# A change to a kernel

A Trainium2 kernel in Tile. Each change is traced through the code before it is run; then its result is given, and at the end why.

## The inputs

From the reference program:

~~~python
D_MODEL = 2048
BATCH = 1
SEQ = 256
DEPTH = 1
HEAD_DIM = 128
SB_HEADS = 8
DSA_HEADS = 8
IDX_HEADS = 16
IDX_DIM = 64
TOPK_MAX = 256
D_FF = 5632
CONV_WIDTH = 3
Q_BLOCK = 128
ROPE_THETA = 10000.0
NORM_EPS = 1e-6
N_MOD = 6
SB_WIDTH = SB_HEADS * HEAD_DIM
DSA_WIDTH = DSA_HEADS * HEAD_DIM
IDX_Q_WIDTH = IDX_HEADS * IDX_DIM
IN_SPLIT_SIZES = (SB_WIDTH, SB_WIDTH, SB_WIDTH, DSA_WIDTH, DSA_WIDTH, DSA_WIDTH,
                  IDX_Q_WIDTH, IDX_DIM, IDX_HEADS, D_MODEL, D_MODEL)
IN_WIDTH = 3 * SB_WIDTH + 3 * DSA_WIDTH + IDX_Q_WIDTH + IDX_DIM + IDX_HEADS + 2 * D_MODEL
N_META = 16
CONV_W = D_MODEL // 2
N_CONV_GROUPS = 16
CONV_K = 3
RWKV_W = D_MODEL // 2
HEAD_N = 64
N_RWKV_HEADS = RWKV_W // HEAD_N
DECAY_LORA = 96
AAA_LORA = 96
GATE_LORA = 256
FFN_K = 3
RMS_EPS = 1e-6
GN_EPS = 64e-5
DECAY_SCALE = math.exp(-0.5)
CONV_COLS = 3 * CONV_W
RWKV_COLS = 3 * RWKV_W + DECAY_LORA + AAA_LORA + GATE_LORA
IN_COLS = CONV_COLS + RWKV_COLS
def setup_inputs(seed=0):
    out = dict(first_inputs(seed))
    for name, value in second_inputs(seed + 1).items():
        if name != "x":
            out[name + "_2"] = value
    return out
def setup_inputs(seed=0):
    import zlib
    import numpy as np
    out = dict(_drawn_inputs(seed))
    spreads = {}
    factors = {'conv_b': 4.674,
     'w_decay_up_2': 8.0,
     'a_up_2': 3.4,
     'k_k_2': 8.0,
     'ln_x_w_2': 2.995,
     'ln_x_b_2': 7.735}
    for name, (base, spread) in spreads.items():
        noise = np.random.default_rng([zlib.crc32(name.encode()), seed]).standard_normal(out[name].shape)
        drawn = base * np.exp(spread * noise) if base else spread * noise
        out[name] = jnp.asarray(drawn.astype(out[name].dtype))
    for name, factor in factors.items():
        out[name] = (out[name] * factor).astype(out[name].dtype)
    return out
~~~

## The kernel

This version passes the check below. Parts that the changes do not touch are left out, as marked.

~~~python
import math
from collections import deque
from contextlib import ExitStack
import numpy as np
import concourse.bass as bass
import concourse.tile as tile
from concourse import mybir
F32 = mybir.dt.float32
F32R = mybir.dt.float32r
I32 = mybir.dt.int32
AF = mybir.ActivationFunctionType
ALU = mybir.AluOpType
PSUM = bass.MemoryType.PSUM
D = 2048
KT = 16
S = 256
NMETA = 16
T2 = S + NMETA
# ... lines 19 to 25 left out
NQ = 4
FQ = FT // NQ
EPS = 1e-6
GN_EPS = 64e-5
DECAY = math.exp(-0.5)
NEG = -1.0e30
MAGIC_RSQ = float(0x5F3759DF)
RAWB = 4
WB = 7
LEAD = 6
NA = 83
NP = 26
PAD = 48
NC = 5
CW = 64 * NC
NB = 8
NEX = 14
HOP = 2
NTD = 6
PEQ = ((2, 4, 6), (2, 4, 6), (2, 4, 6), (1, 3, 5))
SPE = 2
BUSY = 3
PY = 2
GY = 2
# ... lines 50 to 55 stand in the diff
    ("gpm", 16), ("cw2", 24), ("mu", 28), ("w0", 8), ("a0", 8), ("k_k", 8), ("k_a", 8), ("r_k", 8),
    ("ln_w", 8), ("ln_b", 8), ("gpost", 16), ("gpre", 16), ("cffn", 132), ("gpf", 16),
    ("invq", 1), ("invi", 1), ("sgn", 1), ("kmask", 1),
]
PC = {}
# ... lines 61 to 65 left out
CM_LIST = [
    ("ident", 128), ("ones", 128), ("tri", 128), ("past", 128), ("npast", 128), ("ncaus", 128), ("bones", 128),
    ("st", 64), ("sti", 64), ("id64", 64), ("m0", 64),
    ("l0", 64), ("l1", 64), ("l2", 64), ("l3", 64), ("l4", 64), ("l5", 64), ("scan", T2),
# ... lines 70 to 76 left out
def _const_masks():
# ... lines 78 to 83 left out
    put("ident", a == b)
# ... lines 85 to 92 left out
    put("sti", s <= t)
    put("id64", s == t)
    put("m0", (s // 2 == t // 2) & (s % 2 == 1) & (t % 2 == 0))
    for lv in range(6):
        m = 1 << lv
        put(f"l{lv}", (t // (2 * m) == s // (2 * m)) & ((t // m) % 2 == 1) & ((s // m) % 2 == 0))
    sc = np.ones(T2)
    sc[0] = 0
    sc[NMETA::64] = 0
# ... lines 102 to 108 stand in the diff
        self.epi = epi
        self.pre = pre
        self.nk = sum(c[1] for c in chunks)
# ... lines 112 to 118 stand in the diff
        self.dbg = dbg
        e = ctx.enter_context
        self.cp = e(tc.tile_pool(name="const", bufs=1))
        self.rp = e(tc.tile_pool(name="raw", bufs=RAWB))
        self.wp = e(tc.tile_pool(name="w", bufs=WB))
        self.apool = e(tc.tile_pool(name="act", bufs=NA))
        self.yp = e(tc.tile_pool(name="tiny", bufs=24))
        self.ctx = ctx
        self.phase = None
        self.h2d = e(tc.tile_pool(name="h2d", bufs=1, space=bass.MemoryType.DRAM)).tile([KT, 128, TH], F32, name="h2d")
        self.pg = e(tc.tile_pool(name="pg", bufs=4, space=PSUM))
        self.pm = e(tc.tile_pool(name="pm", bufs=4, space=PSUM))
        e(tc.manual_schedule())
        self.enter(0)
        self.first = {}
        self.fill = deque()
        self.epis = []
        self.ticks = 0
        self.nact = 3
        self.bg = None
        self.clock = 0
        self.busy = False
        self.ada_done = set()
    def enter(self, ph):
        if self.phase is not None:
# ... lines 144 to 146 left out
        if ph == 0:
            self.cpool = e(tc.tile_pool(name="first", bufs=8))
            self.capool = e(tc.tile_pool(name="facc", bufs=2))
        elif ph == 1:
            self.accp = e(tc.tile_pool(name="acc", bufs=1))
            self.adap = e(tc.tile_pool(name="ada", bufs=3))
            self.sub1 = e(ExitStack())
            e = self.sub1.enter_context
            self.sp = e(tc.tile_pool(name="sc", bufs=8))
            mp = e(tc.tile_pool(name="score", bufs=1))
            self.sscore = mp.tile([128, 384], F32, name="sscore")
            self.smask = mp.tile([128, 384], F32, name="smask")
        elif ph == 2:
            self.pp = e(tc.tile_pool(name="pair", bufs=NP))
            self.bp = e(tc.tile_pool(name="small", bufs=NB))
# ... lines 162 to 168 stand in the diff
    def p(self):
        return self.pp.tile([128, CW], F32, name="p", tag="p")
    def vp(self):
        return self.pp.tile([128, CW], F32, name="v", tag="v", bufs=4)
    def b(self):
        return self.bp.tile([128, 64], F32, name="b", tag="b")
    def a(self, dt=F32):
        return self.apool.tile([128, T2], dt, name="a", tag="a")
# ... lines 177 to 180 left out
    def mps(self):
        return self.pm.tile([128, 512], F32, name="m", tag="m")
# ... lines 183 to 188 left out
    def act(self, out, in_, f=AF.Copy, **kw):
        self.nc.scalar.activation(out, in_, f, **kw)
    def tt(self, out, a, b, op):
        self.nc.vector.tensor_tensor(out, a, b, op)
    def mul(self, out, a, b):
        self.tt(out, a, b, ALU.mult)
    def add(self, out, a, b):
        self.tt(out, a, b, ALU.add)
    def sub(self, out, a, b):
        self.tt(out, a, b, ALU.subtract)
    def ts(self, out, a, s1, s2=None, op0=ALU.mult, op1=ALU.add):
        if s2 is None:
            self.nc.vector.tensor_scalar(out, a, s1, None, op0)
        else:
            self.nc.vector.tensor_scalar(out, a, s1, s2, op0, op1)
    def stt(self, out, a, s, b, op0=ALU.mult, op1=ALU.add):
        self.nc.vector.scalar_tensor_tensor(out, a, s, b, op0, op1)
    def mm(self, out, l, r, start=True, stop=True):
        self.nc.tensor.matmul(out, l, r, start=start, stop=stop)
    def split(self, src, n, scale=None):
        hi, lo = self.a(F32R), self.a(F32R)
        if scale is None:
            self.act(hi[:, :n], src)
            self.sub(lo[:, :n], src, hi[:, :n].bitcast(F32))
        else:
            self.act(hi[:, :n], src, scale=scale)
            self.stt(lo[:, :n], src, scale, hi[:, :n].bitcast(F32), ALU.mult, ALU.subtract)
        return hi, lo
    def rsq(self, y, v, q, iters):
# ... lines 218 to 228 left out
        for _ in range(iters):
# ... lines 230 to 232 left out
    def rsq_steps(self, y, v, q):
        nv = self.nc.vector
        nv.tensor_scalar(q.bitcast(I32), v.bitcast(I32), 1, None, ALU.logical_shift_right)
        nv.tensor_scalar(y.bitcast(I32), q.bitcast(I32), -1.0, float(0x5F1FFFF9), ALU.mult, ALU.add)
        for c0, c1 in ((-0.703952253, 0.703952253 * 2.38924456), (-0.5, 1.5)):
            yield
# ... lines 239 to 258 stand in the diff
    def bg_step(self):
        if self.bg is not None:
            try:
                next(self.bg)
            except StopIteration:
                self.bg = None
    def bg_until(self, m):
        while m not in self.ada_done:
            self.bg_step()
    def later(self, g):
        it = [g, 0]
        self.fill.append(it)
        return it
    def soon(self, g, hop=HOP):
        self.epis.append([g, self.ticks + hop])
    def step_epis(self):
        self.ticks += 1
        live = []
        for it in self.epis:
            if it[1] <= self.ticks:
                try:
                    it[1] = self.ticks + (next(it[0]) or HOP)
                except StopIteration:
                    continue
            live.append(it)
        self.epis = live
    def force(self, d, k):
        while k not in d:
# ... lines 287 to 289 left out
    def advance(self):
        self.clock += 1
        self.step_epis()
        if self.clock % 7 % 2 == 0 and not self.busy:
            self.bg_step()
        n = 0
        for it in list(self.fill):
            if n >= self.nact:
                break
            n += 1
# ... lines 300 to 307 stand in the diff
        if gens is None:
            while self.fill or self.epis:
                self.advance()
            return
        gens = list(gens)
        while any(g in self.fill for g in gens):
            self.advance()
    def run(self, jobs):
        order = []
        i = 0
        while i < len(jobs):
            grp = [jobs[i]]
            while jobs[i].group is not None and i + len(grp) < len(jobs) and jobs[i + len(grp)].group == jobs[i].group:
                grp.append(jobs[i + len(grp)])
            i += len(grp)
            per = []
            for j in grp:
                sl, k = [], 0
                for ci, (_, nk) in enumerate(j.chunks):
                    for o in range(0, nk, 4):
                        n = min(4, nk - o)
                        sl.append((j, ci, o, k, n))
                        k += n
                per.append(sl)
            for r in range(max(len(p) for p in per)):
                for p in per:
                    if r < len(p):
                        order.append(p[r])
        chunks = []
        for j in jobs:
            for ci in range(len(j.chunks)):
                if j.group != "h1":
                    chunks.append((j, ci))
        left = {}
        for j, ci, o, k, n in order:
            key = k // 4 if j.group == "h1" else (id(j), ci)
            left[key] = left.get(key, 0) + 1
        raw, wt = {}, {}
        nc = self.nc
        st = {"dma": 0, "free": RAWB - KT // 4, "hi": 0, "split": 0}
        def pump_dma():
            while st["dma"] < len(chunks) and st["free"] > 0 and len(self.first) == KT // 4:
                j, ci = chunks[st["dma"]]
                ap, nk = j.chunks[ci]
                t = self.rp.tile([128, KT, 128], F32, name="raw", tag="raw")
                nc.sync.dma_start(t[:, :nk, :], ap)
                raw[id(j), ci] = t
                st["dma"] += 1
                st["free"] -= 1
        def pump_hi(upto):
            while st["hi"] < min(upto, len(order)):
                j, ci, o, k, n = order[st["hi"]]
                key = id(j), ci
                if j.group == "h1":
# ... lines 362 to 372 left out
        def pump_lo(upto):
            while st["split"] < min(upto, st["hi"]):
                j, ci, o, k, n = order[st["split"]]
                hi, r, key = wt[st["split"]]
                lo = self.wp.tile([128, 4, 128], F32R, name="wlo", tag="wlo")
                self.sub(lo[:, :n], r, hi[:, :n].bitcast(F32))
                wt[st["split"]] = (hi, lo)
                st["split"] += 1
                left[key] -= 1
                if left[key] == 0:
                    if j.group != "h1":
# ... lines 384 to 388 left out
        ps = {}
        for i, (j, ci, o, k, n) in enumerate(order):
            if j.group == "h1":
                j.need(k + n)
# ... lines 393 to 396 left out
            if id(j) not in ps:
                if j.pre is not None:
                    j.pre()
                ps[id(j)] = [self.pg.tile([128, 512], F32, name="g", tag="g") for _ in j.outs]
            if j.need is not None:
                j.need(min(j.nk, k + n + 4))
            hi, lo = wt.pop(i)
            for q in range(n):
                kk = k + q
# ... lines 406 to 417 stand in the diff
                self.mm(out, lo[:, q], mh, start=False, stop=(kk == a0 + n0 - 1))
            if k + n == j.nk:
                j.epi(*ps.pop(id(j)))
            self.advance()
    def load_consts(self):
# ... lines 423 to 426 left out
        self.ident, self.ones = self.cmm("ident"), self.cmm("ones")
        self.mod = self.cp.tile([128, 6, KT], F32, name="mod")
        ca = self.tiny(16)
        c0, _ = PC["c"]
        c = self.pc[:, c0:c0 + 16]
        self.act(ca, c, AF.Tanh, scale=0.5)
        self.csil = self.cp.tile([128, KT], F32, name="csil")
        self.stt(self.csil, ca, 1.0, c, ALU.add, ALU.mult)
        self.ts(self.csil, self.csil, 0.5)
        mu0, _ = PC["mu"]
        self.imu = self.cp.tile([128, 28], F32, name="imu")
        self.ts(self.imu, self.pc[:, mu0:mu0 + 28], -1.0, 1.0)
        self.hb = self.cp.tile([128, 16], F32, name="hb")
        w0, _ = PC["w0"]
        self.ts(self.hb, self.pc[:, w0:w0 + 16], 0.5)
        ka0, _ = PC["k_a"]
        self.ika = self.cp.tile([128, 8], F32, name="ika")
        self.ts(self.ika, self.pc[:, ka0:ka0 + 8], -1.0, 1.0)
    def load_x(self):
        self.x = [self.a() for _ in range(KT)]
        for i in range(KT):
            self.nc.sync.dma_start(self.x[i][:, :S], self.ap["xT"][i])
    def ada(self, m, plus_one=False):
# ... lines 450 to 453 left out
        def fetch(i):
# ... lines 455 to 457 left out
            q.append(r)
        for i in range(depth):
            fetch(i)
        for i in range(2 * KT):
            r = q.popleft()
            k, o = i // 2, (i % 2) * w
            for so in range(0, w, step):
                s, s2 = slice(o + so, o + so + step), slice(so, so + step)
                if k == 0:
                    self.ts(acc[:, s], r[:, s2], self.csil[:, 0:1])
# ... lines 468 to 473 left out
        for g in range(4):
            ps = self.mps()
# ... lines 476 to 481 left out
    def modcols(self, m, g, ps, plus_one):
        b0, _ = PC["b_ada"]
# ... lines 484 to 489 left out
    def accum(self, acc, q, n):
        if acc is not None:
            self.nc.gpsimd.tensor_tensor(q[:, :n], q[:, :n], acc[:, :n], ALU.add)
        return q
    def sumsq(self, acc, src, i, n, scale=None):
        q = self.a()
        if scale is None:
# ... lines 497 to 503 left out
    def toksum(self, groups, tiles=(0, 128)):
        ps = self.mps()
# ... lines 506 to 513 left out
        ps = self.mps()
# ... lines 515 to 522 left out
    def rope_tables(self):
# ... lines 524 to 526 left out
        two = 2.0 * math.pi
# ... lines 528 to 591 left out
    def qi_epi(self, j):
        def epi(ps):
# ... lines 594 to 634 left out
    def v_epi(self, store, h):
        def epi(ps):
# ... lines 637 to 649 left out
    def sb_gen(self, h):
        scale = 128.0 ** -0.5
        while h not in self.va:
# ... lines 653 to 662 left out
        self.act(e, e, AF.Exp, scale=-1.0)
# ... lines 664 to 687 left out
        hi, lo = self.split(yp[:, :S], S)
        store[h] = (hi[:, :S], lo[:, :S])
    def dsa_gen(self, h):
        scale = 128.0 ** -0.5
        while h not in self.vb or self.g_idx in self.fill:
# ... lines 693 to 697 left out
        L = self.sc()
        self.stt(L, lp[:, :384], scale, self.smask)
        nm, sm, rs = self.tiny(), self.tiny(), self.tiny()
        segs = ((0, 128), (128, 384))
        for i, (lo, hi) in enumerate(segs):
            self.nc.vector.tensor_reduce(nm[:, i:i + 1], L[:, lo:hi], mybir.AxisListType.X, ALU.max, negate=True)
        yield 2
        for i, (lo, hi) in enumerate(segs):
            self.act(L[:, lo:hi], L[:, lo:hi], AF.Exp, bias=nm[:, i:i + 1], accum_out=sm[:, i:i + 1])
        self.nc.vector.reciprocal(rs[:, 0:2], sm[:, 0:2])
        for i, (lo, hi) in enumerate(segs):
# ... lines 709 to 718 left out
    def build_mixer(self):
# ... lines 720 to 725 left out
        def wj(epi, pre=None, group=None):
# ... lines 727 to 730 left out
        wj(self.kw_epi, group="h1")
# ... lines 732 to 736 left out
        def cp_epi(store, hh):
            def epi(ps):
# ... lines 739 to 742 left out
        def rp_epi(store, hh):
            def epi(ps):
# ... lines 745 to 771 left out
        for j in range(KT):
# ... lines 773 to 777 left out
            jobs.append(Job([(ap["w_a"][j], 8)], mva, S, wa_epi, pre=(lambda: self.drain(sbg)) if j == 0 else None))
        for j in range(KT):
# ... lines 780 to 786 left out
            jobs.append(Job([(ap["w_b"][j], 8)], mvb, S, wb_epi, pre=(lambda: self.drain(dsg)) if j == 0 else None))
# ... lines 788 to 790 left out
        def wo_pre():
# ... lines 792 to 796 left out
            g0, _ = PC["g_ffn"]
# ... lines 798 to 807 left out
        for j in range(KT):
            def epi(ps, j=j):
# ... lines 810 to 836 left out
    def build_ffn1(self):
# ... lines 838 to 865 left out
        hid = {}
        up, down = [], []
        for i in range(FT):
# ... lines 869 to 890 left out
            mv = lambda k: self.force(self.hx, k)
            up.append([Job([(ap["w_up"][2 * i], KT)], mv, SX, ea, pre=norm2 if i == 0 else None, group=g),
                       Job([(ap["w_up"][2 * i + 1], KT)], mv, SX, eb, group=g)])
        for q in range(NQ):
            dj = []
            for j in range(KT):
                def mv(k, q=q):
                    return self.force(hid, q * FQ + k)
                def epi(ps, j=j, q=q):
# ... lines 900 to 903 left out
                dj.append(Job([(ap["w_down"][q, j], FQ)], mv, S, epi,
                              pre=(lambda: self.bg_until(5)) if (q == 0 and j == 0) else None,
                              group="d1" if q == NQ - 1 and j < DG else None))
# ... lines 907 to 919 left out
        z, hi, lo, p, q = self.a(), self.a(F32R), self.a(F32R), self.a(), self.a()
# ... lines 921 to 930 left out
    def meta_prep(self):
# ... lines 932 to 935 left out
        a0, b0 = PC["g_final"][0], PC["gpm"][0]
# ... lines 937 to 952 left out
        ps = self.toksum([[self.s1], [self.s2]])
# ... lines 954 to 992 left out
    def shifted(self, ps, ci, pad=False, skip=0):
# ... lines 994 to 1008 left out
    def build_rwkv(self):
# ... lines 1010 to 1014 left out
        def wj(epi, pre=None, group=None, skip=0):
            mv = (lambda k: tuple(t[:, skip:T2] for t in mvn(k))) if skip else mvn
# ... lines 1017 to 1019 left out
        def lora_epi(i):
            def epi(ps):
                self.drain([self.g_fn])
                def g():
# ... lines 1024 to 1027 left out
                    elif i >= 2:
                        self.act(t, t, AF.Tanh, scale=0.5)
                        yield
                        self.ts(t, t, 1.0, None, ALU.add)
# ... lines 1032 to 1035 left out
                    self.sub(lo, t, hi.bitcast(F32))
                    lora[i] = (hi, lo)
                self.start_epi(g())
            return epi
# ... lines 1040 to 1042 left out
        for i in range(4):
            wj(lora_epi(i), pre=pre0 if i == 0 else None, group="n2", skip=SK if i >= 2 else 0)
        self.yr = {}
        self.pgens = []
        def pair_jobs(p):
            st = {}
            for nm, off in (("r", 0), ("k", 8), ("v", 16)):
                def epi(ps, st=st, nm=nm, ci=off + p):
                    def g():
                        st[nm] = yield from self.shifted(ps, ci, pad=(nm == "v"), skip=SK if nm == "r" else 0)
                    self.start_epi(g())
                wj(epi, skip=SK if nm == "r" else 0)
            def lepi(pd, pa, pgt, st=st, p=p):
                def g():
                    td, ta, g = self.a(), self.a(), self.a()
                    self.act(td, pd[:, :T2], AF.Tanh, scale=0.5, bias=self.hb[:, p:p + 1])
                    self.act(ta, pa[:, :T2], AF.Tanh, scale=0.5, bias=self.hb[:, 8 + p:9 + p])
                    self.act(g, pgt[:, :T2], scale=0.5)
                    yield
                    self.ts(td, td, -0.5 * DECAY, -0.5 * DECAY)
                    self.ts(ta, ta, 0.5, 0.5)
                    st["lw"], st["a"], st["g"] = td, ta, g
                self.start_epi(g())
                self.pgens.append(self.later(self.pair_gen(p, st)))
            jobs.append(Job([(ap["lora"][p], 4)], lambda k: self.force(lora, k), T2, lepi, outs=[(0, 1), (1, 1), (2, 2)]))
        def conv_jobs(i):
            st = {}
            def c_epi(ps, st=st):
                t = self.a()
                self.mul(t[:, SK:T2], ps[:, :T2 - SK], self.r2[:, SK:T2])
                self.mul(t[:, SK:T2], t[:, SK:T2], self.r2[:, SK:T2])
                st["c"] = t
            def h_epi(ps, st=st, i=i):
                def g():
                    t, u = self.a(), self.a()
                    self.mul(t[:, SK:T2], ps[:, :T2 - SK], st["c"][:, SK:T2])
                    w = [self.pcol("cw2", q * 8 + i) for q in range(3)]
                    yield
                    self.act(u[:, :TH], t[:, OFF:T2], scale=w[2])
                    yield
                    self.stt(u[:, :TH], t[:, OFF - 1:T2 - 1], w[1], u[:, :TH])
                    self.stt(u[:, :TH], t[:, OFF - 2:T2 - 2], w[0], u[:, :TH])
                    yield
                    self.mul(u[:, :TH], u[:, :TH], self.r2[:, OFF:T2])
                    st["u"] = u
                self.start_epi(g())
            def b_epi(ps, st=st, i=i):
                def g():
                    t = self.a()
                    self.act(t[:, :TH], ps[:, :TH])
                    yield
                    while "u" not in st:
                        yield
                    u = st["u"]
                    self.mul(u[:, :TH], u[:, :TH], t[:, :TH])
                    self.dump(f"yc{i}", u[:, :TH])
                    yield
                    hi, lo = self.a(F32R), self.a(F32R)
                    self.act(hi[:, :TH], u[:, :TH])
                    yield
                    self.sub(lo[:, :TH], u[:, :TH], hi[:, :TH].bitcast(F32))
                    self.yc[i] = (hi[:, :TH], lo[:, :TH])
                self.start_epi(g())
            wj(c_epi, skip=SK)
            wj(h_epi, skip=SK)
            wj(b_epi, skip=OFF)
        self.yc = {}
# ... lines 1110 to 1117 stand in the diff
        while len(st) < 6:
            yield
        r, k, v, lw, av, gv = (st.pop(n) for n in ("r", "k", "v", "lw", "a", "g"))
        bones = self.cmm("bones")
        W = slice(PAD, CW)
        def padded():
# ... lines 1124 to 1148 stand in the diff
        self.ts(av_[:, 0:1], kk[:, 0:1], -1.0)
        self.ts(av_[:, NMETA:T2:64], kk[:, NMETA:T2:64], -1.0)
        self.mul(bv, kk, av)
        self.mul(bv, bv, Pi)
        yield
        self.ts(av, av, self.pcol("k_a", p), self.ika[:, p:p + 1])
        self.mul(kp, k, av)
        self.mul(kt[:, W], kp, Pi)
        self.mul(rt[:, W], r, P)
        yield
# ... lines 1159 to 1165 stand in the diff
        def outer(ps, l, rr):
            for c, e in units:
                self.mm(ps[H[e], C[c]], l[H[e], C[c]], rr[H[e], C[c]])
        def mk(name, n=NC):
            return self.cmm(name)[:, None, :].to_broadcast([128, n, 64])
        def v3(t, c0=0):
# ... lines 1172 to 1189 stand in the diff
                for e in range(2):
# ... lines 1191 to 1203 stand in the diff
            T, TT, AB = self.p(), self.p(), self.p()
            R["TT"] = TT
            self.act(AB, pA[:, :CW])
            self.mul(v3(T), v3(pB), mk("m0"))
            self.add(v3(T), v3(T), mk("id64"))
            self.mul(v3(TT), v3(pA), mk("l0"))
# ... lines 1210 to 1220 stand in the diff
                X = self.p()
                self.act(X[:, w], px[:, w])
# ... lines 1223 to 1229 stand in the diff
                    for c, e in un:
                        self.mm(pn[H[e], C[c]], TT[H[e], C[c]], X[H[e], C[c]])
                    self.add(T[:, w], T[:, w], pn[:, w])
# ... lines 1233 to 1239 stand in the diff
            return C[c] if e == 0 else C[(c - 1) % NC]
# ... lines 1241 to 1246 stand in the diff
                    self.mm(ur[H[e], 0:64], at[H[e], C[c]], Sm[H[e], 0:64], stop=False)
                self.mm(ur[H[e], 0:64], AK[H[e], C[c]], vt[H[e], tc_(c, e)], start=Sm is None)
            RH = self.b()
            self.act(RH[:, 0:64], ur[:, 0:64])
# ... lines 1251 to 1263 stand in the diff
                if c < NC - 1:
                    self.mm(yps[h, 64:128], btt[h, tc_(c, e)], U[h, 0:64], stop=False)
                    self.mm(yps[h, 64:128], ktt[h, tc_(c, e)], vt[h, tc_(c, e)], start=False)
                if Sm is not None:
                    self.mm(yps[h, 0:64], Sm[h, 0:64], rt[h, C[c]], stop=False)
                self.mm(yps[h, 0:64], U[h, 0:64], RB[h, C[c]], start=Sm is None, stop=False)
                self.mm(yps[h, 0:64], vt[h, tc_(c, e)], RK[h, C[c]], start=False)
            if c < NC - 1:
                Sn = self.b()
                if Sm is not None:
                    self.stt(Sn[:, 0:64], yps[:, 64:128], pend[:, c:c + 1], Sp[:, 0:64])
# ... lines 1275 to 1294 stand in the diff
        self.mul(y, y, yy[:, :TH])
        self.ts(y, y, self.pcol("ln_w", p), self.pcol("ln_b", p))
        yield
        self.add(y, y, bonus[:, :TH])
        self.mul(y, y, gv[:, OFF:T2])
        yield
        hi, lo = self.a(F32R), self.a(F32R)
        self.act(hi[:, :TH], y)
        yield
        self.sub(lo[:, :TH], y, hi[:, :TH].bitcast(F32))
# ... lines 1305 to 1307 left out
    def build_out2(self):
# ... lines 1309 to 1311 left out
        st = {}
# ... lines 1313 to 1318 left out
        for j in range(KT):
# ... lines 1320 to 1325 left out
            jobs.append(Job([(ap["w_out_2"][j, :, 0:8], 8)], lambda k: self.force(self.yc, k), TH, epi1,
                            pre=self.load_h2 if j == 0 else None, group="o1" if j < DG else None))
        for j in range(KT):
            def epi(ps, j=j):
                def g():
# ... lines 1331 to 1337 left out
                    self.act(q2[:, :TH], m[:, :TH], AF.Square, scale=self.pcol("gpost", j))
                    self.act(m[:, :TH], m[:, :TH], scale=self.pcol("gpost", j))
# ... lines 1340 to 1348 left out
            jobs.append(Job([(ap["w_out_2"][j, :, 8:16], 8)], lambda k: self.yr[k], TH, epi,
                            pre=(lambda: self.drain(self.pgens)) if j == 0 else None))
        self.st2 = st
        return jobs
    def post_mix(self):
        st = self.st2
        tiles = (0, 128, TH - 128)
        def spread(y):
            ps = self.mps()
            for j in range(2):
                self.mm(ps[:, 128 * j:128 * j + 128], y[:, j:j + 1].to_broadcast([128, 128]), self.ident)
            self.mm(ps[:, S:TH], y[:, 2:3].to_broadcast([128, 128]), self.ident[:, 128 - HALO:128])
            return ps
        while len(self.hm) < KT:
            self.step_epis()
        v, q, r1 = self.tiny(), self.tiny(), self.tiny()
        self.ts(v[:, :3], self.toksum([st["mm"]], tiles), 1.0 / D, EPS)
# ... lines 1366 to 1369 left out
        def later():
# ... lines 1371 to 1380 left out
            self.ts(v[:, :3], t[:, :3], 1.0 / D, EPS)
# ... lines 1382 to 1389 left out
        def first(j):
# ... lines 1391 to 1399 left out
            self.act(hi[:, :TH], h[:, :TH], scale=self.pcol("gpre", j))
            mid[j] = hi
        def need(k):
            while len(self.n3) < k:
# ... lines 1404 to 1409 left out
        self.need3 = need
    def build_ffn2(self):
        ap = self.ap
        self.n3 = {}
        hid = {}
        def pre():
# ... lines 1416 to 1418 left out
        for i in range(FT):
            st = {}
            def eg(ps, st=st, i=i):
                self.drain([self.g_r2])
                def g():
# ... lines 1424 to 1427 left out
                    self.act(t[:, :S], u[:, 2:TH], scale=w[2])
# ... lines 1429 to 1432 left out
                    yield from self.silu2(st, t, S)
                self.start_epi(g())
            def eu(ps, st=st, i=i):
                def g():
                    u = self.a()
                    self.mul(u[:, :S], ps[:, :S], self.rb2[:, HALO:TH])
                    yield
                    while "a" not in st:
                        yield
# ... lines 1442 to 1452 stand in the diff
            up.append([Job([(ap["w_gu_2"][2 * i], KT)], lambda k: self.n3[k], TH, eg,
                           pre=pre if i == 0 else None, group=g, need=nd),
                       Job([(ap["w_gu_2"][2 * i + 1], KT)],
                           lambda k: tuple(t[:, HALO:TH] for t in self.n3[k]), S, eu, group=g, need=nd)])
        self.f = {}
        for q in range(NQ):
            dj = []
            for j in range(KT):
                def epi(ps, j=j, q=q):
                    if q == 0:
                        self.f[j] = self.a()
# ... lines 1464 to 1470 stand in the diff
                        self.act(self.f[j][:, :S], self.f[j][:, :S], scale=self.pcol("gpf", j))
                        if j == KT - 1:
                            self.fs.append(z)
# ... lines 1474 to 1480 stand in the diff
        self.dump("h3", [t[:, :TH] for t in self.h2])
        self.enter(4)
        rps = self.bcast(self.rstat(self.fs))
        r = self.a()
# ... lines 1485 to 1497 left out
    def start(self):
        nc = self.nc
        self.load_consts()
        chunks = {}
        seq = [(g, kq, m) for g in range(4) for kq in range(8) for m in (1, 0)]
        pos = [0]
        def fetch():
# ... lines 1505 to 1509 left out
            src = self.ap["w_ada"][256 * kq:256 * kq + 256, m * D + 512 * g:m * D + 512 * g + 512]
            nc.sync.dma_start(t, src.rearrange("(k p) c -> p k c", p=128))
            chunks[g, kq, m] = t
            if (kq, m) == (7, 0):
                t = self.rp.tile([128, KT, 128], F32, name="raw", tag="raw")
                src = self.ap["w_in"][0:4, :, 4 * g:4 * g + 4, :].rearrange("n p k c -> p n k c")
                nc.sync.dma_start(t.rearrange("p (n k) c -> p n k c", k=4), src)
                self.first[g] = t
        for _ in range(4):
# ... lines 1519 to 1523 left out
        src = self.ap["positions"]
        nc.sync.dma_start(self.p32[:, :S], bass.AP(tensor=src.tensor, offset=src.offset, ap=[[0, 128], [1, S]]))
        for _ in range(4):
            fetch()
        cb = self.cpool.tile([128, 128 * len(PEK)], F32, name="cb", tag="cb", bufs=1)
# ... lines 1529 to 1531 left out
        gm = self.cp.tile([128, KT], F32, name="gm", tag="gm", bufs=2)
        g0, _ = PC["g_mix"]
        h = self.h
        def xnorm():
            pa, pb = self.mps(), self.mps()
# ... lines 1537 to 1548 left out
            self.ts(v[:, 0:1], pa[:, 0:1], 1.0 / D, EPS)
            self.ts(v[:, 1:2], pb[:, 0:1], 1.0 / D, EPS)
# ... lines 1551 to 1556 left out
        side = self.chain(xnorm(), self.rope_tables())
# ... lines 1558 to 1588 left out
        def finish(g):
# ... lines 1590 to 1593 left out
            ts, his = {}, {}
# ... lines 1595 to 1620 left out
        st = steps()
        def need(k):
# ... lines 1623 to 1629 left out
    def bg_chain(self):
        while len(self.h) < KT:
            yield
        for _ in range(5):
# ... lines 1634 to 1638 left out
        yield from self.ada(5, True)
    def chain(self, *gens):
        for g in gens:
            yield from g
    def all(self, upto=99):
# ... lines 1644 to 1654 left out
        next(r)
        self.bg = self.bg_chain()
        for _ in r:
# ... lines 1658 to 1661 left out
_W = {
    "w_in": (89, 128, KT, 128), "w_ada": (D, 6 * D), "w_a": (KT, 128, 8, 128), "w_b": (KT, 128, 8, 128),
    "w_o": (KT, 128, KT, 128), "w_up": (2 * FT, 128, KT, 128), "w_down": (NQ, KT, 128, FQ, 128),
    "w_in_2": (52, 128, KT, 128), "lora": (8, 128, 4, 128), "w_out_2": (KT, 128, KT, 128),
    "w_gu_2": (2 * FT, 128, KT, 128), "w_down_2": (NQ, KT, 128, FQ, 128),
}
def _blocks(w, order=None):
    k, n = w.shape
    b = w.reshape(k // 128, 128, n // 128, 128).transpose(2, 1, 0, 3)
    if order is not None:
        b = b[order]
# ... lines 1673 to 1680 left out
def layout(inp):
# ... lines 1682 to 1694 left out
    cols = [kw, qi]
    for h in range(NH):
        for s in range(3):
            cols.append(w[:, o[s] + 128 * h:o[s] + 128 * h + 128])
    for h in range(NH):
        for s in range(3, 6):
            cols.append(w[:, o[s] + 128 * h:o[s] + 128 * h + 128])
    for s in (9, 10):
        for j in range(KT):
            cols.append(w[:, o[s] + 128 * j:o[s] + 128 * j + 128])
    out["w_in"] = _blocks(np.concatenate(cols, 1))
# ... lines 1706 to 1711 left out
    def down(a):
        return np.ascontiguousarray(a.reshape(NQ, FQ, 128, KT, 128).transpose(0, 3, 2, 1, 4))
    out["w_down"] = down(g["w_down"][0])
    w2 = g["w_in_2"]
    rw = w2[:, 3072:]
    cols = [_padcols(rw[:, 3072:3168], 128), _padcols(rw[:, 3168:3264], 128), rw[:, 3264:3392], rw[:, 3392:3520]]
    def conv(i):
        for s in (1, 2, 0):
            cols.append(w2[:, 1024 * s + 128 * i:1024 * s + 128 * i + 128])
# ... lines 1721 to 1729 stand in the diff
    out["w_out_2"] = _blocks(g["w_out_2"])
    out["w_gu_2"] = _blocks(g["w_gate_up_2"], inter)
    out["w_down_2"] = down(g["w_down_2"])
    pc = np.zeros((128, NPC), np.float32)
# ... lines 1734 to 1748 left out
    for n, k in (("w0", "w0_2"), ("a0", "a0_2"), ("k_k", "k_k_2"), ("k_a", "k_a_2"), ("ln_w", "ln_x_w_2"),
# ... lines 1750 to 1764 left out
def kernel(**inputs):
    import concourse.bacc as _bacc
    from concourse.bass_utils import run_bass_kernel_spmd as _run
# ... lines 1768 to 1770 left out
    for name, a in arrays.items():
        ap[name] = nc.dram_tensor(name, a.shape, mybir.dt.from_np(a.dtype), kind="ExternalInput").ap()
    ap["yT"] = nc.dram_tensor("yT", (KT, 128, S), F32, kind="ExternalOutput").ap()
# ... lines 1774 to 1778 left out
~~~

## The check

Each version is built for the chip and then run in the instruction-level simulator with its race detector on. The run must end, and the outputs must be finite and agree with the reference within bounds. A version can fail by a data race, a semaphore race, a deadlock, NaN or inf, wrong values, a read of memory that it has not written, or a refusal by the build. The simulator fills memory that was never written with NaN and refuses most reads of bytes that still belong to an earlier tile. Tile gives a tile its slot at its first write; tiles of one tag take their slots in the order in which the code first writes them, while other ready work may be reordered; a deadlock over slots is found when the kernel is built.

## Change 1, to the kernel above

~~~diff
--- before.py
+++ after.py
@@ -50,6 +50,10 @@
 UY = 1
 DG = 3
 SPS = 2
+BP = 2
+CS = 2
+BURST = "burst"
+FULL = "full"
 PEK = sorted(set(sum(PEQ, ())))
 PC_LIST = [
     ("c", 16), ("g_mix", 16), ("g_ffn", 16), ("g_final", 16), ("b_ada", 96), ("conv_w", 264), ("conv_b", 88),
@@ -102,7 +106,7 @@
     put("scan", sc[None, :])
     return out
 class Job:
-    def __init__(self, chunks, mv, n, epi, pre=None, outs=None, group=None, need=None, both=False):
+    def __init__(self, chunks, mv, n, epi, pre=None, outs=None, group=None, need=None):
         self.chunks = chunks
         self.mv = mv
         self.n = n
@@ -112,7 +116,6 @@
         self.outs = outs or [(0, self.nk)]
         self.group = group
         self.need = need
-        self.both = both
 class Builder:
     def __init__(self, nc, tc, ctx, ap, dbg=None):
         self.nc, self.tc, self.ap = nc, tc, ap
@@ -162,7 +165,7 @@
         elif ph == 4:
             self.op = e(tc.tile_pool(name="out", bufs=KT // 2))
         else:
-            self.hp = e(tc.tile_pool(name="hid", bufs=14))
+            self.hp = e(tc.tile_pool(name="hid", bufs=28))
     def enter_sub(self):
         self.sub1.close()
         self.exp = self.phase.enter_context(self.tc.tile_pool(name="ex", bufs=NEX))
@@ -239,20 +242,25 @@
             self.mul(q, y, y)
             self.stt(q, q, c0, v, ALU.mult, ALU.mult)
             self.stt(y, q, c1, y, ALU.add, ALU.mult)
+    def when(self, w):
+        if w in (BURST, FULL):
+            t = self.clock + 1
+            while (t % BP == 0) != (w == BURST):
+                t += 1
+            return t
+        return self.clock + (w or 1)
     def par(self, *gens):
         live = [[g, 0] for g in gens]
-        t = 0
         while live:
             for it in list(live):
-                if it[1] > t:
+                if it[1] > self.clock:
                     continue
                 try:
-                    it[1] = t + (next(it[0]) or 1)
+                    it[1] = self.when(next(it[0]))
                 except StopIteration:
                     live.remove(it)
-            t += 1
             if live:
-                yield
+                yield min(t for _, t in live) - self.clock
     def dump(self, name, t):
         if self.dbg is not None:
             self.dbg(name, t)
@@ -300,8 +308,7 @@
             if it[1] > self.clock:
                 continue
             try:
-                w = next(it[0])
-                it[1] = self.clock + (w or 1)
+                it[1] = self.when(next(it[0]))
             except StopIteration:
                 self.fill.remove(it)
     def drain(self, gens=None):
@@ -406,12 +413,6 @@
                 oi = next(x for x, (a0, n0) in enumerate(j.outs) if a0 <= kk < a0 + n0)
                 a0, n0 = j.outs[oi]
                 out = ps[id(j)][oi][:, :j.n]
-                if j.both:
-                    m = j.mv(kk)
-                    two = ps[id(j)][oi][:, :2 * j.n].rearrange("p (a n) -> p a n", a=2)
-                    self.mm(two, hi[:, q], m, start=(kk == a0), stop=False)
-                    self.mm(out, lo[:, q], m[:, 0], start=False, stop=(kk == a0 + n0 - 1))
-                    continue
                 mh, ml = j.mv(kk)
                 self.mm(out, hi[:, q], mh, start=(kk == a0), stop=False)
                 self.mm(out, hi[:, q], ml, start=False, stop=False)
@@ -1110,8 +1111,10 @@
         pair_jobs(0)
         for p in range(1, 8):
             pair_jobs(p)
-            conv_jobs(p - 1)
-        conv_jobs(7)
+            if p >= CS:
+                conv_jobs(p - CS)
+        for i in range(8 - CS, 8):
+            conv_jobs(i)
         return jobs
     def pair_gen(self, p, st):
         nc = self.nc
@@ -1124,25 +1127,25 @@
             t = self.p()
             nc.gpsimd.memset(t[:, 0:PAD], 0.0)
             return t
-        kkr, sq, L = self.p(), self.p(), self.p()
+        kkr, sq, L = self.a(), self.a(), self.a()
         self.ts(kkr[:, :T2], k, self.pcol("k_k", p))
         self.act(sq[:, :T2], kkr[:, :T2], AF.Square)
         nc.vector.tensor_tensor_scan(L[:, :T2], self.cmm("scan"), lw, 0.0, ALU.mult, ALU.add)
         yield
-        P, Pi = self.p(), self.p()
+        P, Pi = self.a(), self.a()
         self.act(P[:, :T2], L[:, :T2], AF.Exp)
         self.act(Pi[:, :T2], L[:, :T2], AF.Exp, scale=-1.0)
         P, Pi = P[:, :T2], Pi[:, :T2]
-        yield
+        yield FULL
         ss = self.mps()
         self.mm(ss[:, :T2], bones, sq[:, :T2])
-        vv, q, y = (self.p()[:, :T2] for _ in range(3))
+        vv, q, y = (self.a()[:, :T2] for _ in range(3))
         self.ts(vv, ss[:, :T2], 1e-24, None, ALU.max)
         yield from self.rsq_steps(y, vv, q)
         kk = y
         self.mul(kk, kkr[:, :T2], y)
         yield
-        at, bt, kt, rt, kp = padded(), padded(), padded(), padded(), self.p()
+        at, bt, kt, rt, kp = padded(), padded(), padded(), padded(), self.a()
         kp = kp[:, :T2]
         av_, bv = at[:, W], bt[:, W]
         self.stt(av_[:, 1:T2], kk[:, 1:T2], -1.0, P[:, 0:T2 - 1], ALU.mult, ALU.mult)
@@ -1159,7 +1162,6 @@
         self.stt(kp, r, self.pcol("r_k", p), kp, ALU.mult, ALU.mult)
         pend = self.tiny(8)
         nc.vector.tensor_copy(pend[:, 0:NC], P[:, NMETA - 1:T2:64])
-        yield PY
         units = [(c, e) for c in range(NC) for e in range(2)]
         H = [slice(0, 64), slice(64, 128)]
         C = [slice(64 * c, 64 * c + 64) for c in range(NC)]
@@ -1172,18 +1174,24 @@
             return t[:, 64 * c0:CW].rearrange("p (u n) -> p u n", n=64)
         R = {}
         def side():
+            yield BURST
             for nm, l, rr, m in (("AK", kt, at, "st"), ("RB", bt, rt, "sti"), ("RK", kt, rt, "sti")):
                 pq = self.mps()
                 outer(pq, l, rr)
                 R[nm] = self.p()
                 self.mul(v3(R[nm]), v3(pq), mk(m))
-                yield
+                if nm != "RK":
+                    yield BURST
+            ends = {}
             for nm, src in (("v", v), ("b", bt), ("k", kt)):
+                ends[nm] = self.bp.tile([128, 128], F32, name="e", tag="e", bufs=3)
+                self.act(ends[nm].rearrange("p (u n) -> p u n", n=64), src.rearrange("p (u n) -> p u n", n=64)[:, ::1 - NC])
+            for nm, src in (("v", v), ("b", bt), ("k", kt)):
+                yield FULL
                 p0, p1 = self.mps(), self.mps()
                 for c in range(NC - 1):
                     nc.tensor.transpose(p0[:, 128 * c:128 * c + 128], src[:, 64 * c:64 * c + 128], self.ident)
-                nc.tensor.transpose(p1[0:64, 0:128], src[:, C[NC - 1]], self.ident)
-                self.mm(p1[H[1], 64:128], src[H[1], C[0]], self.ident[H[1], H[1]])
+                nc.tensor.transpose(p1[:, 0:128], ends.pop(nm), self.ident)
                 o = R[nm] = self.p()
                 n4 = 64 * (NC - 1)
                 p03 = p0.rearrange("p (u n) -> p u n", n=128)
@@ -1191,13 +1199,13 @@
                     self.act(o[H[e], 0:n4].rearrange("p (u n) -> p u n", n=64), p03[H[e], :, H[e]])
                 nc.vector.tensor_copy(o[H[0], n4:CW], p1[H[0], 0:64])
                 nc.vector.tensor_copy(o[H[1], n4:CW], p1[H[1], 64:128])
-                yield
+            yield FULL
             bs = self.mps()
             self.mm(bs[:, :T2], bones, kp)
-            bonus = R["bonus"] = self.p()
+            bonus = R["bonus"] = self.a()
             self.mul(bonus[:, :TH], bs[:, OFF:T2], v[:, PAD + OFF:CW])
-            yield
         def inverse():
+            yield BURST
             pA, pB = self.mps(), self.mps()
             outer(pA, bt, at)
             outer(pB, at, bt)
@@ -1210,11 +1218,12 @@
             self.add(v3(TT), v3(TT), mk("id64"))
             AL = self.p()
             self.mul(v3(AL), v3(AB), mk("l1"))
-            yield 3
+            yield
             for lv in range(1, 6):
                 c0 = 0 if lv < 4 else 1
                 un = [u for u in units if u[0] >= c0]
                 w = slice(64 * c0, CW)
+                yield BURST
                 px = self.mps()
                 for c, e in un:
                     self.mm(px[H[e], C[c]], AL[H[e], C[c]], T[H[e], C[c]])
@@ -1223,7 +1232,7 @@
                 if lv < 5:
                     AL = self.p()
                     self.mul(v3(AL, c0), v3(AB, c0), mk(f"l{lv + 1}", NC - c0))
-                yield
+                yield BURST
                 pm = self.mps()
                 if lv < 5:
                     pn = self.mps()
@@ -1233,7 +1242,6 @@
                 for c, e in un:
                     self.mm(pm[H[e], C[c]], X[H[e], C[c]], TT[H[e], C[c]])
                 self.add(TT[:, w], TT[:, w], pm[:, w])
-                yield
         yield from self.par(inverse(), side())
         bonus, AK, RB, RK, vt, btt, ktt, TT = (R[n] for n in ("bonus", "AK", "RB", "RK", "v", "b", "k", "TT"))
         def tc_(c, e):
@@ -1241,6 +1249,7 @@
         y = self.p()
         Sm = Sp = None
         for c in range(NC):
+            yield BURST
             ur = self.mps()
             for e in range(2):
                 if Sm is not None:
@@ -1251,13 +1260,13 @@
             if Sm is not None and c < NC - 1:
                 Sp = self.b()
                 self.act(Sp[:, 0:64], Sm[:, 0:64], scale=pend[:, c:c + 1])
-            yield
+            yield BURST
             uq = self.mps()
             for e in range(2):
                 self.mm(uq[H[e], 0:64], TT[H[e], C[c]], RH[H[e], 0:64])
             U = self.b()
             self.act(U[:, 0:64], uq[:, 0:64])
-            yield UY
+            yield BURST
             yps = self.mps()
             for e in range(2):
                 h = H[e]
@@ -1275,20 +1284,19 @@
                 else:
                     self.ts(Sn[:, 0:64], yps[:, 64:128], pend[:, c:c + 1])
                 Sm = Sn
-            yield
             self.act(y[:, C[c]], yps[:, 0:64])
-            yield
+        yield FULL
         y = y[:, PAD + OFF:CW]
         mp = self.mps()
         self.mm(mp[:, :TH], bones, y)
         self.stt(y, mp[:, :TH], -1.0 / 64, y)
         yield
-        sq = self.p()
+        sq = self.a()
         self.act(sq[:, :TH], y, AF.Square)
-        yield 2
+        yield FULL
         vp = self.mps()
         self.mm(vp[:, :TH], bones, sq[:, :TH])
-        vv, q, yy = self.p(), self.p(), self.p()
+        vv, q, yy = self.a(), self.a(), self.a()
         self.ts(vv[:, :TH], vp[:, :TH], 1.0 / 64, GN_EPS)
         yield from self.rsq_steps(yy[:, :TH], vv[:, :TH], q[:, :TH])
         yield
@@ -1442,11 +1450,12 @@
                     t = st["a"]
                     self.stt(t[:, :S], t[:, :S], 0.5, u[:, :S], ALU.mult, ALU.mult)
                     yield
-                    h = self.hp.tile([128, 2, S], F32R, name="h", tag="h")
-                    self.act(h[:, 0], t[:, :S])
-                    yield
-                    self.sub(h[:, 1], t[:, :S], h[:, 0].bitcast(F32))
-                    hid[i] = h
+                    hi = self.hp.tile([128, S], F32R, name="h", tag="h")
+                    lo = self.hp.tile([128, S], F32R, name="h", tag="h")
+                    self.act(hi, t[:, :S])
+                    yield
+                    self.sub(lo, t[:, :S], hi.bitcast(F32))
+                    hid[i] = (hi, lo)
                 self.start_epi(g())
             g = "h3" if i < 2 else None
             nd = (lambda k: self.need3(k)) if i < 2 else None
@@ -1464,7 +1473,6 @@
                         self.act(self.f[j][:, :S], ps[:, :S])
                     else:
                         self.add(self.f[j][:, :S], self.f[j][:, :S], ps[:, :S])
-                    self.add(self.f[j][:, :S], self.f[j][:, :S], ps[:, S:2 * S])
                     if q == NQ - 1:
                         z = self.a()
                         self.act(z[:, :S], self.f[j][:, :S], AF.Square)
@@ -1474,7 +1482,7 @@
                         else:
                             self.fs = [self.accum(self.fs[0] if j else None, z, S)]
                 dj.append(Job([(ap["w_down_2"][q, j], FQ)], lambda k, q=q: self.force(hid, q * FQ + k), S, epi,
-                              group="d2" if q == NQ - 1 and j < DG else None, both=True))
+                              group="d2" if q == NQ - 1 and j < DG else None))
             down.append(dj)
         return self.quarters(up, down)
     def finish(self):
@@ -1721,9 +1729,10 @@
     for p in range(8):
         for s in range(3):
             cols.append(rw[:, 1024 * s + 128 * p:1024 * s + 128 * p + 128])
-        if p:
-            conv(p - 1)
-    conv(7)
+        if p >= CS:
+            conv(p - CS)
+    for i in range(8 - CS, 8):
+        conv(i)
     out["w_in_2"] = _blocks(np.concatenate(cols, 1))
     lo = np.stack([_padrows(g["w_decay_up_2"], 128), _padrows(g["a_up_2"], 128), g["g_up_2"][:128], g["g_up_2"][128:]], 0)
     out["lora"] = np.ascontiguousarray(lo.reshape(4, 128, 8, 128).transpose(2, 1, 0, 3))
~~~

### Trace

1. The hunks, in diff order.
 - Constants `BP`, `CS`, `BURST` and `FULL` are added.
 - `Job` loses `both`.
 - Pool "hid" goes from 14 slots to 28.
 - `when` is new, and `par` now uses `self.clock`.
 - `advance` uses `when`.
 - `run` loses the `both` matmuls.
 - `build_rwkv` delays conv jobs by `CS`.
 - `pair_gen` moves many tiles from tag "p" to tag "a", changes its yields, and adds tag "e" (3 slots) in "small".
 - `side` transposes a gathered 128-column tile into `p1`.
 - `eu` makes two `h` tiles.
 - The down epilogue loses its second add.
 - `layout` reorders the columns of `w_in_2`.

2. `when` and `par`. With `BP = 2`, `BURST` gives the next even clock and `FULL` the next odd one.
 - At clock 6, `BURST` gives 8 and `FULL` gives 7; `t` starts at `clock + 1`, so the loop ends after at most one increment.
 - In `par`, a skipped item has a time above the clock, and a stepped item gets one above it. So `min(t for _, t in live) - self.clock` is at least 1.
 - The integer passes to the outer `when` through `w or 1`.
 - Could a string reach `step_epis`, which adds the yield to `ticks`? The strings are yielded only inside `pair_gen` and its inner generators, and that goes to `self.later`, so into `fill`. Closed.
 - Other callers of `par` are not printed.

3. Order of columns. Jobs run pair 0, pair 1, pair 2, conv 0, pair 3, conv 1, and so on to pair 7, conv 5, conv 6, conv 7. `layout` does the same: `if p >= CS: conv(p - CS)` for p = 2 to 7 gives conv 0 to 5, and then `range(6, 8)`. Each conv keeps its three columns in order. The two sequences agree.

4. The FFN path. Before, `two` accumulated hi times (hi, lo) into 512 columns, and the epilogue added the halves. Now three matmuls write `[:, :256]`: hi·hi with start, hi·lo, and lo·hi, which stops on the last.
 - `hid[i] = (hi, lo)` unpacks at `mh, ml = j.mv(kk)`.
 - With `add(... ps[:, S:2 * S])` removed, nothing reads columns 256 to 511.
 - Bytes: 14 × 2 × 256 × 4 = 28672, and 28 × 256 × 4 = 28672, the same. Fourteen hid entries still fit.

5. The gathered `ends`. `src.rearrange("p (u n) -> p u n", n=64)[:, ::1 - NC]` has u = 5 and step -4, which selects blocks 4 and 0.
 - `ends` therefore holds block 4 in columns 0 to 63 and block 0 in 64 to 127.
 - After the full transpose, row r of `p1` is column r of `ends`. `p1[H[0], 0:64]` is block 4 of source partitions 0 to 63, and `p1[H[1], 64:128]` is block 0 of partitions 64 to 127. The removed pair of instructions produced exactly these.
 - `tc_` for e = 1, c = 0 maps to C[4], where the second copy writes. Values agree.
 - The operand is a negative element step in a free dimension on ScalarE. The Trainium skill's SBUF page describes an operand as a start address and step/count pairs after the partition dimension, which leaves room for it. Whether the slicing accepts a negative step is not printed; this stays a risk for the build.
 - Pad columns 0 to 47: `padded` memsets them for bt and kt, and v comes from `shifted(pad=True)`. The former transposes of `src[:, 0:128]` read them too.

6. Slots of tag "e". Three tiles are written in one step at clock 2k+4 and are read at 2k+5, 2k+7 and 2k+9. Could another pair write its three inside that window?
 - Pairs become ready at least 13 advances apart: three 16-block jobs of 4 advances each, plus one lora job.
 - All follow the same yields, so a delay by parity moves a pair by a clock or two, well under the gap of about eight. Readiness keeps the windows apart at the start. Later starts follow earlier finishes, which keep the same spacing.

7. Slots of tag "p", 26. Per pair, the prelude now holds only at, bt, kt and rt.
 - Late in the inverse: at, rt, AK, RB, RK, v, b, k, T, TT, AB, AL, X, with brief extra ones, about 14.
 - In the chunk loop: at, rt, AK, RB, RK, v, b, k, TT, y, which is 10.
 - Stretches, in clocks: prelude about 12, inverse about 24, loop 15 bursts or 30, tail about 9, so about 75 in all.
 - Two pairs together need 10 + 14 = 24, which fits.
 - With three concurrent and ready 13 clocks apart, pair 0 in the loop (10), pair 1 ending its inverse or in its loop (10 to 14) and pair 2 in its inverse (14) would need about 34. A write of pair 2 would then wait for releases by instructions queued behind it on the same engine.
 - The constructor says `self.nact = 3`. It is a mutable attribute, and its value during the second mixer is set, if anywhere, in lines left out. The suspicion neither closes nor becomes certain.

8. Slots of tag "a", 83. A pair's prelude peaks at r, k, av, gv, kkr, sq, P, Pi, vv, q, y, about 11, then falls to gv and kp, later bonus. The split inputs, if 16 hi/lo pairs in "a", take 32; lora takes 8. Late in the phase, yc about 10 and yr 4 to 8 are live; waiting pairs hold 5 each. The sum comes near 80, so the margin is small. The delayed convs hold back yc tiles and so help.

9. Other tags. "v" has 4 slots: with two pairs running, pairs 4 to 7 are the widest overlap, which is 4. "b" has 8: the removed trailing yields shorten nothing's validity, since RH, U, Sp and Sn are about 4 per pair. Space: tag "e" adds 3 × 512 = 1536 bytes per partition in "small"; the const pool is partly unprinted, so no total can be formed.

10. Removed yields. `self.act(y[:, C[c]], yps[:, 0:64])` now directly follows the Sn step, and both read `yps` after its last matmul; Tile orders them by tracked dependencies. `sq`, `bonus` and `yy` are written over `:TH` or `:T2` before the same ranges are read. `pend` is copied from P before P's last release. No unwritten read appears.

11. Weighing. Values, column order, PSUM use and tile contents trace correctly. The riskiest new access is the reversed block gather into `ends`, closed on values by the mapping of blocks 4 and 0 through `tc_`. The main possible failure is a slot deadlock on tag "p" or "a" if three pairs truly run at once; next is a refusal of the negative slice or of the small added space. None is certain from the printed lines, so the forecast leans to a pass.

Verdict before the run: it passes the check (chance of passing: 62 in 100).

### Result

The version deadlocked.

~~~text
DeadlockException: Deadlock detected!
Tile raw_23500 (needed by I-23501, InstDMACopy from kernel.py::360) is waiting for a slot of tag 'raw' (without tag= or offset=, a tile's tag is its name) of pool 'raw' (bufs=4); all of that tag's slots are held by raw_22767, raw_22933, raw_23125, raw_23303.
Tile p_23477 (needed by I-23478, InstActivation from kernel.py::193) is waiting for a slot of tag 'p' (without tag= or offset=, a tile's tag is its name) of pool 'pair' (bufs=26); all of that tag's slots are held by p_22219, p_22225, p_22345, p_22365, p_22445, p_22518, p_22555, p_22626, p_22706, p_22751, p_22757, p_22908, p_22909, p_22910, p_22929, p_23024, p_23111, p_23151, p_23191, p_23233, p_23287, p_23289, p_23291, p_23293, p_23329, p_23374.
Tile m_23546 (needed by I-23547, InstMatmult from kernel.py::210) is waiting for a slot of tag 'm' (without tag= or offset=, a tile's tag is its name) of pool 'pm' (bufs=4); all of that tag's slots are held by m_23453, m_23454, m_23485, m_23537.
If the tiles on a line above must be live at the same time, raise bufs= for their tag or give some of them another tag.
  line 1783, in kernel: with tile.TileContext(nc) as tc, ExitStack() as ctx:
~~~

## Trying a fix

Step 7 raised this fault and left it open. All 26 slots of tag p are held, and p_23477 is the inverse's AB: pA m_23453, pB m_23454 and twenty matmuls precede T, TT, AB. Recounted: the oldest pair holds 10 (p_22219 onward), the middle one, with T, TT, AB at p_22908 to p_22910, holds 12, and the third only its padded p_23287 to p_23293. The repair must keep a third pair from taking slots.

~~~diff
--- before.py
+++ after.py
@@ -1046,4 +1046,5 @@
         self.yr = {}
         self.pgens = []
+        self.pair_live = 0
         def pair_jobs(p):
             st = {}
@@ -1146,4 +1147,7 @@
         self.mul(kk, kkr[:, :T2], y)
         yield
+        while self.pair_live >= 2:
+            yield
+        self.pair_live += 1
         at, bt, kt, rt, kp = padded(), padded(), padded(), padded(), self.a()
         kp = kp[:, :T2]
@@ -1286,4 +1290,5 @@
                 Sm = Sn
             self.act(y[:, C[c]], yps[:, 0:64])
+        self.pair_live -= 1
         yield FULL
         y = y[:, PAD + OFF:CW]
~~~

At most two pairs stand between their padded tiles and the end of the chunk loop: about 14 slots in the inverse, 10 in the loop and one or two y tiles of finished loops, 25 to 26 against 26. The last reads of a leaving pair are issued before its place is given away. The new risk is tag a: a waiting pair keeps about seven tiles, which brings the count near 81 of 83. Tag v stays within 4 by the same clocks. Chance of passing: 66 in 100.

The patched version passed the check.

The run confirms that a limit of two pairs between `padded()` and the end of the chunk loop removes this deadlock; it was not run on a chip. The patch cures the fault and gives up a third pair's overlap there. "The repair must keep a third pair from taking slots" is too strong: a larger `NP` or other spacing through `CS` might also do, untested. The forecast's 81 tiles of tag "a" rests partly on left-out lines. "Tag v stays within 4 by the same clocks" does not follow: a waiting pair holds its `v` tile longer, so the clocks are not the same. Only the pass shows that this tag does not block.

## Why change 1 failed

Two rules decide: the one under "The check", that a tile gets its slot at its first write, and the one that `e(tc.manual_schedule())` in the constructor sets, that each engine issues its instructions in the order written. `AB`'s first write is an activation, so the ScalarE instructions written after it, among them the older pairs' copies out of PSUM such as `RH` and `X`, cannot go ahead of it. Before the change, the conv order and the plain `yield`s likely kept fewer full pairs open on the same 26 slots.

On a chip. The build stops while the instructions are being ordered, so no program exists and nothing reaches a chip.

The trace in hindsight. Step 7 reached the right tag and left it open; step 11 named it as the main possible failure and still leaned to a pass. "Two pairs together need 10 + 14 = 24, which fits" is true of two pairs alone. In the message a third pair's four `padded()` tiles stand beside them, 10 + 12 + 4 = 26, so `AB` finds no slot. The step quoted `self.nact = 3` but left open whether three pairs run at once. Step 9's count of tag "v" also takes two pairs running for granted.

The trace's own figures pointed to overlap: about 75 clocks per pair, against readiness 13 advances apart where no conv intervenes, and about 25 with one conv. Step 3 listed pair 2 directly after pair 1 but did not draw from it that `if p >= CS` removes conv 0 from between them. Step 7 counted the chunk loop's 30 clocks but did not set them against the 20 that the old four one-clock yields per chunk gave.

Step 7 also did not follow the "m" slots. `pA` and `pB` take two of four before `AB` is written, and the message shows m_23546 waiting with both still held. The oldest pair has all its "p" tiles but still needs "m" slots to finish its chunk loop and release them.

The other risks named in steps 5 and 6, the negative slice and tag "e", remain in the patched version, which passed with both.

To carry over. When a change stretches interleaved generators or reorders the jobs that feed them, divide each generator's life by the spacing of its starts, and add every open one's tiles, prelude included, against the tag's `bufs`. Then check whether the blocked first write also holds PSUM slots that the older generators need.
